# Filler matmuls on the tensor engine around its semaphore waits, from the memory projections to the start of the expert loop

A Trainium2 kernel in raw Bass, reviewed for correctness before it was run.

## The reference

~~~python
import jax, jax.numpy as jnp
from jax import lax
import numpy as np
D_MODEL = 1024
BATCH = 1
SEQ = 256
DEPTH = 1
DEC_BATCH = 8
DEC_SEQ = 1
PAST_LEN = 2048
PAGE_SIZE = 128
HEAD_DIM = 64
ATTN_WIDTH = D_MODEL // 2
ATTN_HEADS = ATTN_WIDTH // HEAD_DIM
IDX_HEADS = 8
IDX_DIM = 64
TOPK_MAX = 256
Q_BLOCK = 128
POOL_WIDTH = D_MODEL - ATTN_WIDTH
POOL_WINDOWS = (2, 4, 8, 16)
POOL_GROUPS = len(POOL_WINDOWS)
POOL_CG = POOL_WIDTH // POOL_GROUPS
POOL_MAX = max(POOL_WINDOWS)
MIX_WIDTH = ATTN_WIDTH + POOL_WIDTH
IN_SPLITS = (ATTN_WIDTH, HEAD_DIM, HEAD_DIM, POOL_WIDTH, IDX_HEADS * IDX_DIM, IDX_DIM, IDX_HEADS)
IN_WIDTH = sum(IN_SPLITS)
N_MEM = 256
MEM_HEADS = 4
MEM_HEAD_DIM = D_MODEL // 8
N_EXPERTS = 32
TOP_K = 4
D_FF = D_MODEL
SWIGLU_LIMIT = 7.0
SWIGLU_ALPHA = 1.702
ROPE_THETA = 10000.0
EPS = 1e-6
NEG = -1e30
kernel_name = 'hymba_dsa_pool_moe_decode_step'
def rms_norm(x, g):
    xf = x.astype(jnp.float32)
    y = xf * lax.rsqrt(jnp.mean(xf * xf, axis=-1, keepdims=True) + EPS)
    return (y * g.astype(jnp.float32)).astype(x.dtype)
def rope(x, pos):
    half = x.shape[-1] // 2
    inv = ROPE_THETA ** (-jnp.arange(half, dtype=jnp.float32) / half)
    ang = pos.astype(jnp.float32)[:, None] * inv[None, :]
    shape = (1, x.shape[1]) + (1,) * (x.ndim - 3) + (half,)
    cos = jnp.cos(ang).reshape(shape)
    sin = jnp.sin(ang).reshape(shape)
    x1 = x[..., :half].astype(jnp.float32)
    x2 = x[..., half:].astype(jnp.float32)
    return jnp.concatenate([x1 * cos - x2 * sin, x2 * cos + x1 * sin], axis=-1).astype(x.dtype)
def project_in(xn, w_in, pos):
    Bn, Tn = xn.shape[:2]
    z = jnp.einsum('btd,dn->btn', xn, w_in)
    cuts = [int(c) for c in np.cumsum(IN_SPLITS)[:-1]]
    q, k, v, u, qi, ki, wi = jnp.split(z, cuts, axis=-1)
    q = rope(q.reshape(Bn, Tn, ATTN_HEADS, HEAD_DIM), pos)
    k = rope(k, pos)
    qi = rope(qi.reshape(Bn, Tn, IDX_HEADS, IDX_DIM), pos)
    ki = rope(ki, pos)
    return q, k, v, u, qi, ki, wi
def indexer_scores(qi, wi, ki, pos_q, pos_k):
    s = jnp.einsum('bqhd,bsd->bqhs', qi, ki).astype(jnp.float32) * (IDX_DIM ** -0.5)
    w = wi.astype(jnp.float32) * (IDX_HEADS ** -0.5)
    score = jnp.einsum('bqh,bqhs->bqs', w, jax.nn.relu(s))
    return jnp.where(pos_k[None, None, :] <= pos_q[None, :, None], score, NEG)
def attend_selected(q, ksel, vsel, valid):
    logits = jnp.einsum('bqhd,bqkd->bqhk', q, ksel).astype(jnp.float32) * (HEAD_DIM ** -0.5)
    logits = jnp.where(valid[:, :, None, :], logits, NEG)
    p = jax.nn.softmax(logits, axis=-1)
    return jnp.einsum('bqhk,bqkd->bqhd', p.astype(vsel.dtype), vsel)
def gather_rows(rows, idx):
    return jax.vmap(lambda r, i: r[i])(rows, idx)
def dsa_prompt(q, k, v, qi, ki, wi):
    Bn, Tn = q.shape[:2]
    topk = min(TOPK_MAX, Tn // 4)
    pos_k = jnp.arange(Tn, dtype=jnp.int32)
    def block(start):
        qb = lax.dynamic_slice_in_dim(q, start, Q_BLOCK, axis=1)
        qib = lax.dynamic_slice_in_dim(qi, start, Q_BLOCK, axis=1)
        wib = lax.dynamic_slice_in_dim(wi, start, Q_BLOCK, axis=1)
        pos_q = start + jnp.arange(Q_BLOCK, dtype=jnp.int32)
        score = indexer_scores(qib, wib, ki, pos_q, pos_k)
        _, sel = lax.top_k(score, topk)
        valid = sel <= pos_q[None, :, None]
        return attend_selected(qb, gather_rows(k, sel), gather_rows(v, sel), valid)
    starts = jnp.arange(Tn // Q_BLOCK, dtype=jnp.int32) * Q_BLOCK
    out = lax.map(block, starts)
    return out.transpose(1, 0, 2, 3, 4).reshape(Bn, Tn, ATTN_WIDTH)
def dsa_sample(q, k_new, v_new, qi, ki_new, wi, cache_k, cache_v, cache_idx_k, page_table):
    DB, DS = q.shape[:2]
    past = page_table.shape[1] * PAGE_SIZE
    L = past + DS
    topk = min(TOPK_MAX, L // 4)
    ki_past = cache_idx_k[page_table].reshape(DB, past, IDX_DIM)
    ki_all = jnp.concatenate([ki_past, ki_new.astype(ki_past.dtype)], axis=1)
    pos_q = past + jnp.arange(DS, dtype=jnp.int32)
    pos_k = jnp.arange(L, dtype=jnp.int32)
    score = indexer_scores(qi, wi, ki_all, pos_q, pos_k)
    _, sel = lax.top_k(score, topk)
    valid = sel <= pos_q[None, :, None]
    is_past = sel < past
    psel = jnp.minimum(sel, past - 1)
    phys = jax.vmap(lambda pt, i: pt[i])(page_table, psel // PAGE_SIZE)
    off = psel % PAGE_SIZE
    nsel = jnp.clip(sel - past, 0, DS - 1)
    ksel = jnp.where(is_past[..., None], cache_k[phys, off], gather_rows(k_new, nsel).astype(cache_k.dtype))
    vsel = jnp.where(is_past[..., None], cache_v[phys, off], gather_rows(v_new, nsel).astype(cache_v.dtype))
    return attend_selected(q, ksel, vsel, valid).reshape(DB, DS, ATTN_WIDTH)
def pool_mixer(u, prefix, pos, pool_w, pool_scale):
    Bn, Tn, C = u.shape
    P = prefix.shape[1]
    buf = jnp.concatenate([prefix, u.astype(prefix.dtype)], axis=1)
    cs = jnp.cumsum(buf.astype(jnp.float32), axis=1)
    cs = jnp.pad(cs, ((0, 0), (1, 0), (0, 0)))
    end = P + 1 + jnp.arange(Tn)
    groups = []
    for g, w in enumerate(POOL_WINDOWS):
        lo, hi = g * POOL_CG, (g + 1) * POOL_CG
        s = cs[:, end, lo:hi] - cs[:, end - w, lo:hi]
        cnt = jnp.minimum(w, pos + 1).astype(jnp.float32)
        groups.append(s / cnt[None, :, None])
    pooled = jnp.stack(groups, axis=2) - u.astype(jnp.float32).reshape(Bn, Tn, POOL_GROUPS, POOL_CG)
    y = jnp.einsum('btgc,gce->btge', pooled.astype(u.dtype), pool_w).reshape(Bn, Tn, C) * pool_scale
    return y, buf[:, -(POOL_MAX - 1):]
def mem_kv(mem, w_mk, w_mv):
    return jnp.einsum('bmd,dhe->bmhe', mem, w_mk), jnp.einsum('bmd,dhe->bmhe', mem, w_mv)
def mem_attend(xn, mk, mv, w_mq, w_mo):
    q = jnp.einsum('btd,dhe->bthe', xn, w_mq)
    logits = jnp.einsum('bthe,bmhe->bhtm', q, mk).astype(jnp.float32) * (MEM_HEAD_DIM ** -0.5)
    p = jax.nn.softmax(logits, axis=-1)
    o = jnp.einsum('bhtm,bmhe->bthe', p.astype(mv.dtype), mv)
    return jnp.einsum('bthe,hed->btd', o, w_mo)
def moe(tok, router_w, router_b, w_up, b_up, w_down, b_down):
    logits = (tok @ router_w + router_b).astype(jnp.float32)
    vals, idx = lax.top_k(logits, TOP_K)
    gates = jax.nn.softmax(vals, axis=-1)
    combine = jnp.sum(jax.nn.one_hot(idx, N_EXPERTS, dtype=jnp.float32) * gates[..., None], axis=1)
    def expert(acc, xs):
        wu, bu, wd, bd, c = xs
        h = tok @ wu + bu
        gate = jnp.minimum(h[:, :D_FF], SWIGLU_LIMIT)
        up = jnp.clip(h[:, D_FF:], -SWIGLU_LIMIT, SWIGLU_LIMIT)
        act = gate * jax.nn.sigmoid(SWIGLU_ALPHA * gate) * (up + 1.0)
        out = act @ wd + bd
        return acc + c[:, None] * out.astype(jnp.float32), None
    acc0 = jnp.zeros(tok.shape, jnp.float32)
    acc, _ = lax.scan(expert, acc0, (w_up, b_up, w_down, b_down, combine.T))
    return acc.astype(tok.dtype)
def setup_inputs(seed: int = 0) -> dict:
    key = jax.random.key(seed)
    ks = jax.random.split(key, 32)
    n_pages = PAST_LEN // PAGE_SIZE
    n_used = DEC_BATCH * n_pages
    n_pool = n_used + n_used // 4
    f32 = jnp.float32
    def nrm(k, shape, scale=1.0):
        return jax.random.normal(k, shape, f32) * scale
    def gain(k, shape):
        return 1.0 + 0.05 * jax.random.normal(k, shape, f32)
    page_table = jax.random.permutation(ks[0], n_pool)[:n_used].reshape(DEC_BATCH, n_pages).astype(jnp.int32)
    return {
        'x_prompt': nrm(ks[1], (BATCH, SEQ, D_MODEL)),
        'x_sample': nrm(ks[2], (DEC_BATCH, DEC_SEQ, D_MODEL)),
        'mem_prompt': nrm(ks[3], (BATCH, N_MEM, D_MODEL)),
        'cache_k': nrm(ks[4], (DEPTH, n_pool, PAGE_SIZE, HEAD_DIM)),
        'cache_v': nrm(ks[5], (DEPTH, n_pool, PAGE_SIZE, HEAD_DIM)),
        'cache_idx_k': nrm(ks[6], (DEPTH, n_pool, PAGE_SIZE, IDX_DIM)),
        'state_pool': nrm(ks[7], (DEPTH, DEC_BATCH, POOL_MAX - 1, POOL_WIDTH)),
        'cache_mem_k': nrm(ks[8], (DEPTH, DEC_BATCH, N_MEM, MEM_HEADS, MEM_HEAD_DIM)),
        'cache_mem_v': nrm(ks[9], (DEPTH, DEC_BATCH, N_MEM, MEM_HEADS, MEM_HEAD_DIM)),
        'page_table': page_table,
        'norm_mix': gain(ks[10], (DEPTH, D_MODEL)),
        'w_in': nrm(ks[11], (DEPTH, D_MODEL, IN_WIDTH), D_MODEL ** -0.5),
        'pool_w': nrm(ks[12], (DEPTH, POOL_GROUPS, POOL_CG, POOL_CG), POOL_CG ** -0.5),
        'pool_scale': gain(ks[13], (DEPTH, POOL_WIDTH)),
        'w_o': nrm(ks[14], (DEPTH, MIX_WIDTH, D_MODEL), MIX_WIDTH ** -0.5),
        'norm_mem': gain(ks[15], (DEPTH, D_MODEL)),
        'w_mq': nrm(ks[16], (DEPTH, D_MODEL, MEM_HEADS, MEM_HEAD_DIM), D_MODEL ** -0.5),
        'w_mk': nrm(ks[17], (DEPTH, D_MODEL, MEM_HEADS, MEM_HEAD_DIM), D_MODEL ** -0.5),
        'w_mv': nrm(ks[18], (DEPTH, D_MODEL, MEM_HEADS, MEM_HEAD_DIM), D_MODEL ** -0.5),
        'w_mo': nrm(ks[19], (DEPTH, MEM_HEADS, MEM_HEAD_DIM, D_MODEL), (MEM_HEADS * MEM_HEAD_DIM) ** -0.5),
        'norm_ffn': gain(ks[20], (DEPTH, D_MODEL)),
        'router_w': nrm(ks[21], (DEPTH, D_MODEL, N_EXPERTS), D_MODEL ** -0.5),
        'router_b': nrm(ks[22], (DEPTH, N_EXPERTS), 0.01),
        'w_up': nrm(ks[23], (DEPTH, N_EXPERTS, D_MODEL, 2 * D_FF), D_MODEL ** -0.5),
        'b_up': nrm(ks[24], (DEPTH, N_EXPERTS, 2 * D_FF), 0.01),
        'w_down': nrm(ks[25], (DEPTH, N_EXPERTS, D_FF, D_MODEL), D_FF ** -0.5),
        'b_down': nrm(ks[26], (DEPTH, N_EXPERTS, D_MODEL), 0.01),
        'norm_final': gain(ks[27], (D_MODEL,)),
    }
def reference(x_prompt, x_sample, mem_prompt, cache_k, cache_v, cache_idx_k, state_pool,
              cache_mem_k, cache_mem_v, page_table, norm_mix, w_in, pool_w, pool_scale, w_o,
              norm_mem, w_mq, w_mk, w_mv, w_mo, norm_ffn, router_w, router_b, w_up, b_up,
              w_down, b_down, norm_final):
    B, T = x_prompt.shape[:2]
    DB, DS = x_sample.shape[:2]
    past = page_table.shape[1] * PAGE_SIZE
    pos_p = jnp.arange(T, dtype=jnp.int32)
    pos_s = past + jnp.arange(DS, dtype=jnp.int32)
    h_p, h_s = x_prompt, x_sample
    k_p_l, v_p_l, ki_p_l, pool_p_l, mk_p_l, mv_p_l = [], [], [], [], [], []
    k_s_l, v_s_l, ki_s_l, pool_s_l = [], [], [], []
    for l in range(DEPTH):
        q, k, v, u, qi, ki, wi = project_in(rms_norm(h_p, norm_mix[l]), w_in[l], pos_p)
        attn = dsa_prompt(q, k, v, qi, ki, wi)
        prefix = jnp.zeros((B, POOL_MAX - 1, POOL_WIDTH), u.dtype)
        pool, pool_state = pool_mixer(u, prefix, pos_p, pool_w[l], pool_scale[l])
        h_p = h_p + jnp.einsum('btc,cd->btd', jnp.concatenate([attn, pool], axis=-1), w_o[l])
        k_p_l.append(k)
        v_p_l.append(v)
        ki_p_l.append(ki)
        pool_p_l.append(pool_state)
        q, k, v, u, qi, ki, wi = project_in(rms_norm(h_s, norm_mix[l]), w_in[l], pos_s)
        attn = dsa_sample(q, k, v, qi, ki, wi, cache_k[l], cache_v[l], cache_idx_k[l], page_table)
        pool, pool_state = pool_mixer(u, state_pool[l], pos_s, pool_w[l], pool_scale[l])
        h_s = h_s + jnp.einsum('btc,cd->btd', jnp.concatenate([attn, pool], axis=-1), w_o[l])
        k_s_l.append(k)
        v_s_l.append(v)
        ki_s_l.append(ki)
        pool_s_l.append(pool_state)
        mk, mv = mem_kv(mem_prompt, w_mk[l], w_mv[l])
        h_p = h_p + mem_attend(rms_norm(h_p, norm_mem[l]), mk, mv, w_mq[l], w_mo[l])
        h_s = h_s + mem_attend(rms_norm(h_s, norm_mem[l]), cache_mem_k[l], cache_mem_v[l], w_mq[l], w_mo[l])
        mk_p_l.append(mk)
        mv_p_l.append(mv)
        tok = jnp.concatenate([rms_norm(h_p, norm_ffn[l]).reshape(B * T, -1),
                               rms_norm(h_s, norm_ffn[l]).reshape(DB * DS, -1)], axis=0)
        ffn = moe(tok, router_w[l], router_b[l], w_up[l], b_up[l], w_down[l], b_down[l])
        h_p = h_p + ffn[:B * T].reshape(h_p.shape)
        h_s = h_s + ffn[B * T:].reshape(h_s.shape)
    y_prompt = rms_norm(h_p, norm_final)
    y_sample = rms_norm(h_s, norm_final)
    new_k_p = jnp.stack(k_p_l)
    new_v_p = jnp.stack(v_p_l)
    new_idx_k_p = jnp.stack(ki_p_l)
    new_pool_p = jnp.stack(pool_p_l)
    new_mem_k_p = jnp.stack(mk_p_l)
    new_mem_v_p = jnp.stack(mv_p_l)
    new_k_s = jnp.stack(k_s_l)
    new_v_s = jnp.stack(v_s_l)
    new_idx_k_s = jnp.stack(ki_s_l)
    new_pool_s = jnp.stack(pool_s_l)
    return (y_prompt, y_sample, new_k_p, new_v_p, new_idx_k_p, new_pool_p, new_mem_k_p, new_mem_v_p, new_k_s, new_v_s, new_idx_k_s, new_pool_s)
_drawn_inputs = setup_inputs
def setup_inputs(seed=0):
    import zlib
    import numpy as np
    out = dict(_drawn_inputs(seed))
    spreads = {}
    factors = {'norm_mem': 3.632, 'b_up': 8.0, 'b_down': 8.0}
    for name, (base, spread) in spreads.items():
        noise = np.random.default_rng([zlib.crc32(name.encode()), seed]).standard_normal(out[name].shape)
        drawn = base * np.exp(spread * noise) if base else spread * noise
        out[name] = __import__('jax').numpy.asarray(drawn.astype(out[name].dtype))
    for name, factor in factors.items():
        out[name] = (out[name] * factor).astype(out[name].dtype)
    return out
~~~

## The kernel before

This version passed the check below.

Parts that the change does not touch are left out, as marked.

~~~python
from contextlib import ExitStack
import numpy as np
import concourse.bass as bass
from concourse import mybir
ALU = mybir.AluOpType
ACT = mybir.ActivationFunctionType
F32 = mybir.dt.float32
BF16 = mybir.dt.bfloat16
I32 = mybir.dt.int32
AX = mybir.AxisListType
P = 128
D = 1024
KD = D // P
TP = 256
TS = 8
NT = TP + TS
ROWS = [128, 128, TS]
HD = 64
NH = 8
IN_W = 1736
Z_FIRST = [13, 9, 10, 11, 12, 4, 0]
ROPED = (13, 9, 10, 11, 12, 4, 0, 1, 2, 3)
PAST = 2048
PAGE = 128
NPG = PAST // PAGE
NKEY = PAST + 1
TOPK_P = 64
TOPK_S = 256
POOL_W = (2, 4, 8, 16)
NM = 256
MH = 4
NE = 32
TOPE = 4
DFF = D
SLOTS = 64
MAX_J = (NT + SLOTS - 1) // SLOTS
LIST = 64
BIG = 1.0e30
FMAX = 3.0e38
EPS = 1e-6
ROUNDS = [28, 24, 20, 16, 12, 8, 4, 0]
UNIT = 2048
BODY = 10
PARTS = 6
RING = 10
def shape_constants():
# ... lines 47 to 52 left out
    cos, sin = np.cos(ang).astype(np.float32), np.sin(ang).astype(np.float32)
    c["ident"] = np.eye(P)
    c["swap"] = np.eye(P)[p ^ half]
    c["cos"] = cos.T[p % half]
# ... lines 57 to 60 left out
    c["invcnt"] = np.stack([np.tile(1.0 / np.minimum(w, np.arange(16) + 1), (P, 1)) for w in POOL_W], 1)
# ... lines 62 to 76 left out
    c["head_of_row"] = ew
    mb = np.zeros((P, 2, 8))
    ws = np.zeros((P, 2, P))
    eb = np.zeros((P, 2, P))
    for s in range(2):
        for q in range(P):
            mb[q, s, 4 * s + b4[q]] = 1
            if 8 <= j[q] < 16:
                ws[q, s, p // 16 == 4 * s + b4[q]] = 1
        for q in range(P):
            if j[q] < 8:
                eb[(4 * s + b4[q]) * 16, s, q] = BIG
    c["sample_of_row"] = mb
    c["score_rows"] = ws
    c["spread_rows"] = eb
    c["iota64"] = np.tile(np.arange(SLOTS), (P, 1))
    c["before"] = (p[:, None] < p[None, :])
    c["experts"] = np.tile(np.arange(NE), (P, MAX_J - 1))
    c["bases"] = np.tile(np.repeat(np.arange(1, MAX_J) * SLOTS, NE), (P, 1))
    c["item_no"] = (p - (NE - 1))[:, None]
    c["first_items"] = np.where(p < NE, p, 0)[:, None]
    c["part32"] = np.tile((p % 32)[:, None], (1, SLOTS))
# ... lines 99 to 103 left out
GROUPS = {
    "first": ["ident", "swap", "cos", "sin", "invcnt", "state_window", "block16", "steps", "head_of_row",
              "sample_of_row", "diag8"],
    "causal": ["causal0", "causal1"],
# ... lines 108 to 121 left out
def psum_jobs():
# ... lines 123 to 140 left out
    js += [("pT", 0, 0, g) for g in range(2)] + [("mk", 0)]
    js += [("mb", c, s) for c in range(4) for s in range(2)] + [("mbn",)]
    js += [("pT", 1, kt, g) for kt in range(2) for g in range(2)]
    js += [("pv", 0), ("pv", 1)]
# ... lines 145 to 164 left out
def build(nc, ins, outs, consts, ybuf):
# ... lines 166 to 170 left out
    with ExitStack() as ctx:
        sems = {}
        def S(name):
            if name not in sems:
                sems[name] = ctx.enter_context(nc.semaphore(name))
            return sems[name]
        SHIFT = 8
        NMISC = 16344
        mem = ctx.enter_context(nc.sbuf_tensor("mem", [P, 18 * UNIT + NMISC], F32))
# ... lines 180 to 203 left out
        where, width = const_layout()
        group_at = {"first": top[0], "causal": home(12) + 2048, "rows": home(4) + IN_W, "spread": home(5) + IN_W}
        misc(width["first"])
        def const(name, *dims):
            g, a, n = where[name]
            v = at(group_at[g] + a, n)
            if dims:
                v = v.rearrange("p (a b) -> p a b", b=dims[-1])
            return v
        ident = const("ident")
        hT = misc(KD, NT)
        qT_off = top[0]
# ... lines 216 to 223 left out
        UT = misc(4, 16 + NT)
# ... lines 225 to 241 left out
        QB = misc(TS, 32)
        KN = misc(TS)
# ... lines 244 to 253 left out
        vflat_off = top[0]
        group_at["late"] = vflat_off
        vflat = misc(512)
        pnew = misc(2, P)
# ... lines 258 to 271 left out
        KT = [unit(8, P, 32), unit(10, P, 32)]
# ... lines 273 to 276 left out
        LG = at(0, 2, NKEY)
        XS = at(2 * NKEY, NKEY)
        ZS = at(3 * NKEY, NKEY)
        RL = at(3 * NKEY, 2, 512)
# ... lines 281 to 293 left out
        PBZ = at(home(15) + 256, 2, TS, 32)
        QMZ = at(temp_off, MH, TS, 32)
# ... lines 296 to 298 left out
        etab = at(UT_off, D)
        xe = at(group_at["first"] + P, 512)
        xeT = at(group_at["first"] + P + 512, 4, P)
        gate_b = at(temp_off, 512)
        sig_b = at(temp_off + 512, 512)
# ... lines 304 to 325 left out
        ST = misc(NT)
# ... lines 327 to 341 left out
        psum = ctx.enter_context(nc.psum_tensor("psum", [P, 8 * 512], F32))
        banks = [psum[:, b * 512:(b + 1) * 512] for b in range(8)]
        jobs = psum_jobs()
        number = {j: n for n, j in enumerate(jobs)}
        assert len(number) == len(jobs)
        def take(pe, *job):
            n = number[job]
            if n >= 8:
                pe.wait_ge(S(f"drained{n % 8}"), n // 8)
            return banks[n % 8]
        def filled(*job):
            return S(f"filled{number[job] % 8}")
        def drained(*job):
            return S(f"drained{number[job] % 8}")
        def result(eng, *job):
            n = number[job]
            eng.wait_ge(S(f"filled{n % 8}"), n // 8 + 1)
            return banks[n % 8]
        def wait_drained(eng, *job):
            n = number[job]
# ... lines 362 to 365 left out
        WS = const("score_rows", 2, P)
# ... lines 367 to 402 left out
        def _(sp):
            def load(dst, src, name):
                sp.dma_start(dst, src).then_inc(S(name), 16)
            first = group_at["first"]
            load(at(first, P), consts["first"][:, 0:P], "ident_in")
            for t in range(2):
                load(x_nat[:, t, :], x_prompt[0, t * P:(t + 1) * P, :], "x_in")
# ... lines 410 to 414 left out
            for k in range(KD):
                load(w_in_sb[k], w_in[0, k * P:(k + 1) * P, :], f"w_in{k}")
                if k == 5:
                    for g in ("rows", "spread"):
                        load(at(group_at[g], width[g]), consts[g], "row_tables_in")
                if k == 1:
                    load(at(first + P, width["first"] - P), consts["first"][:, P:], "consts_in")
            load(at(group_at["causal"], width["causal"]), consts["causal"], "causal_in")
            load(stn[0:120, :], state_pool[0].rearrange("b r c -> (b r) c"), "state_in")
            load(pw_sb, pool_w[0].rearrange("g c e -> c g e"), "pool_w_in")
# ... lines 425 to 440 left out
            wait_filled(sp, "spv")
            load(at(group_at["late"], width["late"]), consts["late"], "late_tables_in")
            wait_filled(sp, "spo")
            load(km_raw, cache_mem_k[0].rearrange("b (t p) h e -> p b t (h e)", p=P), "km_in")
# ... lines 445 to 552 left out
            pool.memset(ST, 0.0).then_inc(S("st_zero"), 1)
            wait_drained(pool, "rl")
            pool.memset(outb, 0.0).then_inc(S("rows_zero"), 1)
            pool.wait_ge(S("rows_zero"), 1)
            pool.dma_start(outb[0:NE, :], b_down[0]).then_inc(S("down_bias_in"), 16)
            pool.wait_ge(S("stored_small"), 16 * 11)
            pool.wait_ge(S("stored_mk"), 32)
            pool.wait_ge(S("stored_un"), 32)
        @block.tensor
        def _(pe):
            def done(ins, *job):
                ins.then_inc(filled(*job), 1)
            pe.wait_ge(S("ident_in"), 16)
            pe.wait_ge(S("x_in"), 48)
            for k in range(KD):
                b = take(pe, "xT", k)
                for t in range(3):
                    r = ROWS[t]
                    ins = pe.transpose(b[:, t * P:t * P + r], x_nat[0:r, t, k * P:(k + 1) * P], ident[0:r, 0:r])
                done(ins, "xT", k)
            pe.wait_ge(S("gains_in"), 64)
            b = take(pe, "gainT")
            done(pe.transpose(b[:, 0:28], gn[0:28, :], ident[0:28, 0:28]), "gainT")
            b = take(pe, "rs")
            pe.wait_ge(S("ones_set"), 1)
            pe.wait_ge(S("xdiag_ready"), 3)
            for r in range(3):
                w = ROWS[r]
                ins = pe.matmul(b[:, r * P:r * P + w], ones[0:w, :], xdiag[0:w, r, 0:w], start=True, stop=True)
            done(ins, "rs")
            def sum_squares(n):
                b = take(pe, "ss", n)
                pe.wait_ge(S("squares_added"), (n - 1) * (KD - 2))
                pe.matmul(b[:, 0:NT], ones, xnT[:, 0, :], start=True, stop=False)
                pe.wait_ge(S("squares"), (n - 1) * KD)
                done(pe.matmul(b[:, 0:NT], ones, xnT[:, KD - 1, :], start=False, stop=True), "ss", n)
            def z_rows(b, m, k):
                w = min(P, IN_W - m * P)
                return pe.matmul(b[0:w, 0:NT], w_in_sb[k][:, m * P:m * P + w], xnT[:, k, :],
                                 start=(k == 0), stop=(k == KD - 1))
            def z_tile(m):
                b = take(pe, "z", m)
                for k in range(KD):
                    ins = z_rows(b, m, k)
                done(ins, "z", m)
            def swap_halves(m):
                w = 64 if m in (4, 13) else P
                b = take(pe, "sw", m)
                wait_drained(pe, "z", m)
                if m == 13:
                    pe.wait_ge(S("consts_in"), 16)
                done(pe.matmul(b[0:w, 0:NT], const("swap")[0:w, 0:w], roped(m), start=True, stop=True), "sw", m)
            zb = [take(pe, "z", m) for m in Z_FIRST]
            for k in range(KD):
                pe.wait_ge(S(f"w_in{k}"), 16)
                pe.wait_ge(S("xn_ready"), k + 1)
                for b, m in zip(zb, Z_FIRST):
                    ins = z_rows(b, m, k)
                    if k == KD - 1:
                        done(ins, "z", m)
            def head_products(tag, qq, lo, hi, t, gs=(0, 1)):
# ... lines 614 to 625 left out
            def turn_keys(i):
# ... lines 627 to 630 left out
                for j in range(4):
                    ins = pe.transpose(b[:, j * P:(j + 1) * P], both[:, (4 * i + j) % 32, :], ident)
                done(ins, "kt", i)
            def sample_logits(c):
# ... lines 635 to 651 left out
            def turn_values(i):
# ... lines 653 to 656 left out
                for j in range(4):
                    ins = pe.transpose(b[:, j * P:(j + 1) * P], v_raw[:, :, 4 * i + j], ident)
                done(ins, "vt", i)
            def count(r):
                b = take(pe, "cnt", r)
                pe.wait_ge(S("enough"), r + 1)
# ... lines 663 to 669 left out
            for t in range(3):
                ins = pe.transpose(b[0:ROWS[t], t * 72:(t + 1) * 72], kiT[0:72, t * P:t * P + ROWS[t]],
                                   ident[0:72, 0:72])
            done(ins, "kin")
            b = take(pe, "wr")
# ... lines 675 to 689 left out
            for t in range(3):
                ins = pe.transpose(b[0:ROWS[t], t * P:(t + 1) * P], kvT[:, t * P:t * P + ROWS[t]], ident)
            done(ins, "kvn")
            z_tile(5)
# ... lines 694 to 708 left out
            for g in range(4):
                wait_drained(pe, "z", 5 + g)
                ins = pe.transpose(b[0:23, g * P:(g + 1) * P], UT[:, g, 16 + 241:16 + 264], ident)
            done(ins, "un")
            b = take(pe, "st")
# ... lines 714 to 747 left out
            turn_values(1)
            count(0)
            for i in (2, 3, 4):
                turn_values(i)
            count(1)
            head_products("lg", qT, kvT, k2, 1, (0,))
            turn_values(5)
            count(2)
            head_products("lg", qT, kvT, k2, 1, (1,))
            turn_values(6)
            count(3)
            for r in range(4, 7):
                for i in range(3 * r - 5, 3 * r - 2):
                    turn_values(i)
                count(r)
            pe.wait_ge(S("mem_in"), 16)
            for k in range(0, KD, 2):
                b = take(pe, "memT", k)
                for j in range(2):
                    for t in range(2):
                        ins = pe.transpose(b[:, j * 256 + t * P:j * 256 + (t + 1) * P],
                                           mem_nat[:, t, (k + j) * P:(k + j + 1) * P], ident)
                done(ins, "memT", k)
            count(7)
            def turn_probs(t, kt, g):
                b = take(pe, "pT", t, kt, g)
                pe.wait_ge(S("prob_p_ready"), t + 1)
                for i in range(4):
                    ins = pe.transpose(b[:, i * P:(i + 1) * P], prob[t][:, 4 * g + i, kt * P:(kt + 1) * P], ident)
                done(ins, "pT", t, kt, g)
            def memory_product(tag, t, w):
                b = take(pe, tag, t)
                for k in range(KD):
                    ins = pe.matmul(b[:, :], memT[:, k, t * P:(t + 1) * P], w[:, k, :],
                                    start=(k == 0), stop=(k == KD - 1))
                done(ins, tag, t)
            for g in range(2):
                turn_probs(0, 0, g)
            pe.wait_ge(S("w_mk_in"), 16)
            for k in range(0, KD, 2):
                wait_drained(pe, "memT", k)
            memory_product("mk", 0, w_mk_sb)
            pe.wait_ge(S("drop_ready"), 1)
            pe.wait_ge(S("spread_ready"), 1)
            for c in range(4):
                for s in range(2):
                    b = take(pe, "mb", c, s)
                    done(pe.matmul(b[:, :], spread[:, s, :], drop[:, c * 512:(c + 1) * 512], start=True, stop=True),
                         "mb", c, s)
            b = take(pe, "mbn")
            for s in range(2):
                ins = pe.matmul(b[:, s:s + 1], spread[:, s, :], drop[:, PAST:NKEY], start=True, stop=True)
            done(ins, "mbn")
            for kt in range(2):
                for g in range(2):
                    turn_probs(1, kt, g)
            for t in range(2):
                b = take(pe, "pv", t)
                for kt in range(t + 1):
                    for g in range(2):
                        wait_drained(pe, "pT", t, kt, g)
                for pair in range(4):
                    for kt in range(t + 1):
                        for o in range(2):
                            ins = pe.matmul(b[64 * o:64 * o + 64, pair * P:(pair + 1) * P], kvn[:, kt, 64:128],
                                            probT[t][:, kt, 2 * pair + o, :], start=(kt == 0), stop=(kt == t),
                                            skip_group_check=True)
                done(ins, "pv", t)
            pe.wait_ge(S("pooled_ready"), 4)
            pe.wait_ge(S("pooled_s"), 4)
            pe.wait_ge(S("pool_w_in"), 16)
            for g in range(4):
                b = take(pe, "pw", g)
                done(pe.matmul(b[:, 0:NT], pw_sb[:, g, :], pooled[:, g, :], start=True, stop=True), "pw", g)
            memory_product("mk", 1, w_mk_sb)
            for s in range(2):
                pe.wait_ge(S("prob_s_ready"), s + 1)
                for g in range(4):
                    b = take(pe, "spT", s, g)
                    for i in range(4):
                        ins = pe.transpose(b[:, i * P:(i + 1) * P], LG[:, s, (4 * g + i) * P:(4 * g + i + 1) * P], ident)
                    done(ins, "spT", s, g)
            b = take(pe, "spn")
            for s in range(2):
                ins = pe.transpose(b[0:1, s * P:(s + 1) * P], LG[:, s, PAST:NKEY], ident)
            done(ins, "spn")
            b = take(pe, "spv")
# ... lines 835 to 856 left out
            for s in range(2):
                ins = pe.transpose(b[0:HD, s * P:(s + 1) * P], spo[:, s, :], ident)
            done(ins, "spo")
            wait_drained(pe, "spo")
# ... lines 861 to 873 left out
            for g in range(2):
                b = take(pe, "mkT", g)
                for i in range(2):
                    for t in range(2):
                        h = 2 * g + i
                        ins = pe.transpose(b[:, i * NM + t * P:i * NM + (t + 1) * P],
                                           mknat[:, t, h * P:(h + 1) * P], ident)
                done(ins, "mkT", g)
            sum_squares(2)
# ... lines 883 to 905 left out
            for i in range(16):
                b = take(pe, "ckT", i)
                n = i // 2
                for j in range(2):
                    h = 2 * (i % 2) + j
                    for t in range(2):
                        ins = pe.transpose(b[:, j * NM + t * P:j * NM + (t + 1) * P],
                                           km_raw[:, n, t, h * P:(h + 1) * P], ident)
                done(ins, "ckT", i)
            b = take(pe, "sml")
# ... lines 916 to 923 left out
            for t in range(2):
                for m in range(2):
                    b = take(pe, "mpT", t, m)
                    pe.wait_ge(S("mprob_ready"), t + 1)
                    for h in range(MH):
                        ins = pe.transpose(b[:, h * P:(h + 1) * P], mprob[:, t, h * NM + m * P:h * NM + (m + 1) * P],
                                           ident)
                    done(ins, "mpT", t, m)
            b = take(pe, "smT")
            pe.wait_ge(S("smp_ready"), 1)
            for m in range(2):
                ins = pe.transpose(b[:, m * P:(m + 1) * P], smp[:, m * P:(m + 1) * P], ident)
            done(ins, "smT")
            for h in range(MH):
# ... lines 938 to 944 left out
                done(ins, "mpv", h)
            wait_drained(pe, "smT")
            pe.wait_ge(S("vm_in"), 16)
            for s in range(2):
                b = take(pe, "smv", s)
                for m in range(2):
                    for b4 in range(4):
                        n = 4 * s + b4
                        ins = pe.matmul(b[32 * b4:32 * b4 + 32, :], PBZ[:, m, n, :], vm[:, n, m, :],
                                        start=(m == 0), stop=(m == 1), skip_group_check=True)
                done(ins, "smv", s)
            for s in range(2):
                b = take(pe, "omt", s)
                wait_drained(pe, "smv", s)
                for h in range(MH):
                    ins = pe.transpose(b[:, h * P:(h + 1) * P], os_[:, s, h * P:(h + 1) * P], ident)
                done(ins, "omt", s)
            for h in range(MH):
                wait_drained(pe, "mpv", h)
            for s in range(2):
                wait_drained(pe, "omt", s)
            pe.wait_ge(S("w_mo_in"), 16)
            for m in range(KD):
                b = take(pe, "mo", m)
                for h in range(MH):
                    ins = pe.matmul(b[:, 0:NT], w_mo_sb[:, h, m * P:(m + 1) * P], omT[:, h, :],
                                    start=(h == 0), stop=(h == MH - 1))
                done(ins, "mo", m)
            sum_squares(3)
            b = take(pe, "rl")
            pe.wait_ge(S("router_in"), 32)
            for r in range(3):
                for k in range(KD):
                    if r == 0:
                        pe.wait_ge(S("xn_ready"), 2 * KD + k + 1)
                    ins = pe.matmul(b[0:ROWS[r], r * NE:(r + 1) * NE], xnT[:, k, r * P:r * P + ROWS[r]], rw_sb[:, k, :],
                                    start=(k == 0), stop=(k == KD - 1))
            done(ins, "rl")
            for r in range(3):
                for g in range(2):
                    b = take(pe, "xr", r, g)
                    for i in range(4):
                        k = 4 * g + i
                        ins = pe.transpose(b[0:ROWS[r], i * P:(i + 1) * P], xnT[:, k, r * P:r * P + ROWS[r]], ident)
                    done(ins, "xr", r, g)
            b = take(pe, "pos")
            pe.wait_ge(S("masks_ready"), 1)
            for r in range(3):
                for r2 in range(r):
                    pe.matmul(b[0:ROWS[r], r * NE:(r + 1) * NE], ones[:, 0:ROWS[r]], maskr[:, r2, :],
                              start=(r2 == 0), stop=False)
                pe.matmul(b[0:ROWS[r], r * NE:(r + 1) * NE], const("before")[0:ROWS[r], 0:ROWS[r]],
                          maskr[0:ROWS[r], r, :], start=(r == 0), stop=True)
            for r in range(3):
                ins = pe.matmul(b[:, 96:128], ones[0:ROWS[r], :], maskr[0:ROWS[r], r, :], start=(r == 0), stop=(r == 2))
            done(ins, "pos")
            psx, psx_t, psa_t, psh0, psh1, pso, psy0, psy1 = banks
            pss_t = psa_t
            held = number[("pos",)] % 8
            assert held in (5, 6, 7)
            gate_bank, item_bank = [banks[n] for n in (2, 5, 6, 7) if n != held][:2]
            for n in range(8):
                if n != held:
                    last = max(v for v in number.values() if v % 8 == n)
                    pe.wait_ge(S(f"drained{n}"), last // 8 + 1)
            def gather_prompts(nth):
                pe.wait_ge(S("slots_ready"), nth)
                for r in range(2):
                    for o in range(2):
                        pe.matmul(psx[64 * o:64 * o + 64, :], slot_of[:, r, :], xn01[:, r, o * 512:(o + 1) * 512],
                                  start=(r == 0), stop=False, skip_group_check=True)
            def gather_samples_and_bias():
                for o in range(2):
                    for g, ps in enumerate((psh0, psh1)):
                        rows = slice(32 + 32 * g, 64 + 32 * g)
                        pe.matmul(ps[64 * o:64 * o + 64, :], esel[rows, :], ybias[rows, o * 512:(o + 1) * 512],
                                  start=True, stop=False, skip_group_check=True)
                for o in range(2):
                    ins = pe.matmul(psx[64 * o:64 * o + 64, :], slot_of[0:TS, 2, :],
                                    etab[0:TS, o * 512:(o + 1) * 512], start=False, stop=True, skip_group_check=True)
                ins.then_inc(S("xe_full"), 1)
            def turn_tokens(nth):
                pe.wait_ge(S("xe_copied"), nth)
                for c in range(4):
                    ins = pe.transpose(psx_t[:, c * P:(c + 1) * P], xe[:, c * P:(c + 1) * P], ident)
                ins.then_inc(S("xet_full"), 1)
            def turn_slots(src):
                for r in range(3):
                    w = ROWS[r]
                    ins = pe.transpose(psa_t[:, r * P:r * P + w], src[0:w, r, :], ident[0:w, 0:w])
                ins.then_inc(S("st_full"), 1)
            def turn_activations():
                for c in range(4):
                    ins = pe.transpose(psa_t[:, c * P:(c + 1) * P], sig_b[:, c * P:(c + 1) * P], ident)
                ins.then_inc(S("actt_full"), 1)
            spread_banks = (psy0, psy1, psx, psx_t)
# ... lines 1041 to 1115 left out
            def turn_residual(r, half):
                w, ps = ROWS[r], tiles[r][0]
                for k in range(4 * half, 4 * half + 4):
                    pe.matmul(ps[0:w, k * P:(k + 1) * P], hT[:, k, r * P:r * P + w], ident,
                              start=(k % 4 == 0), stop=False, skip_group_check=True)
            def spread_before_last(r, half):
# ... lines 1122 to 1133 left out
                        if (g, k) == (0, 7):
                            ins.then_inc(S("gate_full"), 1)
                    ins.then_inc(S("part_read" if part < 3 else "up_full"), 1)
                    if part == 0:
                        pe.wait_ge(S("gated_ready"), n + 1)
                        turn_slots(gated)
                        for half in range(2):
                            turn_residual(0, half)
                    elif part == 1:
                        for half in range(2):
                            turn_residual(1, half)
                        pe.wait_ge(S("st_copied"), pair + 2)
                        turn_slots(gated_l)
                    elif part == 2:
                        pe.wait_ge(S("rows_out"), n + 1)
                        pe.wait_ge(S("rows_out2"), n + 1)
                        for r in range(2):
                            for half in range(2):
                                spread_before_last(r, half)
                pe.wait_ge(S("gate_ready"), n + 1)
                turn_residual(2, 0)
                spread_before_last(2, 0)
                pe.wait_ge(S("st_copied"), pair + 3)
                pe.wait_ge(S("act_ready"), n + 1)
                turn_activations()
                turn_residual(2, 1)
                spread_before_last(2, 1)
                pe.wait_ge(S("actt_copied"), n + 1)
                down_part(j, 1, 0, (0, 1, 2, 3))
                down_part(j, 1, 1, (4, 5, 6, 7))
            gather_prompts(1)
            pe.wait_ge(S("expert_bias_in"), 32)
            gather_samples_and_bias()
            pe.wait_ge(S("items_found"), 2)
            pe.matmul(item_bank[:, 0:LIST], ones, diag_e, start=True, stop=True)
            pe.matmul(item_bank[:, 128:128 + LIST], ones, diag[:, 0:LIST], start=True, stop=True
                      ).then_inc(S("items_spread"), 1)
            turn_tokens(1)
            pe.wait_ge(S("gates_ready"), 1)
            for r in range(3):
                ins = pe.transpose(gate_bank[0:NE, r * P:r * P + ROWS[r]], meta[0:ROWS[r], r, 1, :],
                                   ident[0:ROWS[r], 0:ROWS[r]])
            ins.then_inc(S("gates_turned"), 1)
            pe.wait_ge(S("down_bias_in"), 16)
            wait_drained(pe, "pos")
            pe.wait_ge(S("st_copied"), 1)
            pe.wait_ge(S("list_ready"), 3)
            loops = pe.value_load(n_loops[0:1, :], min_val=3, max_val=5)
            with pe.Fori(0, loops) as j:
                for i in range(BODY):
                    expert(j, i, j * BODY + i, j * (BODY // 2) + i // 2)
            expert(loops, 0, loops * BODY, loops * (BODY // 2))
            last_expert(loops, loops * BODY + 1, loops * (BODY // 2))
            pe.wait_ge(S("rows_out"), loops * BODY + 3)
            pe.wait_ge(S("st_copied"), loops * (BODY // 2) + 3)
            for ps, r in tiles:
                w = ROWS[r]
                for o in range(2):
                    ins = pe.matmul(ps[0:w, o * 512:(o + 1) * 512], ST_l[64 * o:64 * o + 64, r * P:r * P + w],
                                    outb_l[64 * o:64 * o + 64, :], start=False, stop=True, skip_group_check=True)
                ins.then_inc(S("y_sum"), 1)
        @block.scalar
        def _(act):
            def copy(out, in_, *job):
                ins = act.activation(out, in_, ACT.Copy)
                if job:
                    ins.then_inc(drained(*job), 1)
                return ins
            def squares(n, tag):
                act.activation(stat[:, 60:61], stat[:, 61:62], ACT.Sqrt)
                for m in range(KD):
                    wait_drained(act, tag, m)
                    act.activation(xnT[:, m, :], hT[:, m, :], ACT.Square).then_inc(S("squares"), 1)
            def root(n):
                b = result(act, "ss", n)
# ... lines 1209 to 1415 left out
            def copy_tokens(nth):
                act.wait_ge(S("xe_full"), nth)
                act.activation(xe, banks[0][:, :], ACT.Copy).then_inc(S("xe_copied"), 1)
            def copy_turned(nth):
                act.wait_ge(S("xet_full"), nth)
                act.activation(xeT.rearrange("p c q -> p (c q)"), banks[1][:, :], ACT.Copy).then_inc(S("xet_copied"), 1)
            act.wait_ge(S("top_ready"), 1)
            for r in range(3):
# ... lines 1424 to 1428 left out
            act.wait_ge(S("st_zero"), 1)
            gate_bank = [banks[n] for n in (2, 5, 6, 7) if n != number[("pos",)] % 8][0]
            act.activation(ST[0:NE, :], gate_bank[0:NE, 0:NT], ACT.Copy).then_inc(S("st_copied"), 1)
            act.wait_ge(S("list_ready"), 3)
            loops = act.value_load(n_loops[0:1, :], min_val=3, max_val=5)
            def turn_out(dst, n):
                act.wait_ge(S("st_full"), n + 1)
                act.activation(dst, banks[2][:, 0:NT], ACT.Copy).then_inc(S("st_copied"), 1)
            def expert(b, n, pair, last):
                if last:
# ... lines 1439 to 1442 left out
                act.wait_ge(S("actt_full"), n + 1)
                act.activation(actT.rearrange("p c q -> p (c q)"), banks[2], ACT.Copy).then_inc(S("actt_copied"), 1)
                if not last:
                    copy_tokens(n + 2)
# ... lines 1447 to 1449 left out
                if not last:
                    act.wait_ge(S("down_full"), n + 1)
                    act.activation(outb[64 * b:64 * b + 64, 512:1024], banks[5][64:128, :], ACT.Copy
                                   ).then_inc(S("rows_out2"), 1)
            with act.Fori(0, loops) as j:
# ... lines 1455 to 1469 left out
        def _(dve):
# ... lines 1471 to 1514 left out
            for r in range(3):
                dve.tensor_scalar(xdiag[:, r, :], ident, stat[:, 56 + r:57 + r], None, ALU.mult
                                  ).then_inc(S("xdiag_ready"), 1)
            for k in range(1, KD, 2):
# ... lines 1519 to 1702 left out
            for c in range(4):
                for s in range(2):
                    b = result(dve, "mb", c, s)
                    v = LG[:, s, c * 512:(c + 1) * 512]
                    dve.scalar_tensor_tensor(out=v, in0=v, scalar=HD ** -0.5, in1=b[:, :], op0=ALU.mult, op1=ALU.add
                                             ).then_inc(drained("mb", c, s), 1)
            b = result(dve, "mbn")
            v = LG[:, :, PAST:NKEY].rearrange("p s o -> p (s o)")
# ... lines 1711 to 1713 left out
            for s in range(2):
                for c in range(4):
                    wait_drained(dve, "mb", c, s)
                dve.tensor_reduce(stat[:, s:s + 1], LG[:, s, :], AX.X, ALU.max, negate=True).then_inc(S("max_s"), 1)
            for s in range(2):
# ... lines 1719 to 1855 left out
            link(dve.scalar_tensor_tensor(out=stat[:, 41:42], in0=stat[:, 42:43], scalar=1.0e6, in1=stat[:, 41:42],
                                          op0=ALU.mult, op1=ALU.add))
            dve.tensor_scalar(diag_e, ident[:, 0:LIST], stat[:, 40:41], None, ALU.mult).then_inc(S("items_found"), 1)
            dve.tensor_scalar(diag, ident, stat[:, 41:42], None, ALU.mult).then_inc(S("items_found"), 1)
            dve.tensor_copy(n_loops, stat[:, 43:44]).then_inc(S("list_ready"), 1)
            dve.wait_ge(S("items_spread"), 1)
            b = [banks[n] for n in (2, 5, 6, 7) if n != number[("pos",)] % 8][1]
            dve.tensor_copy(item_e[0:1, :], b[0:1, 0:LIST]).then_inc(S("list_ready"), 1)
            dve.tensor_copy(item_x, b[:, 0:LIST]).then_inc(S("dve_step"), step())
# ... lines 1865 to 1893 left out
            def activate(n):
                dve.wait_ge(S("gate_full"), n + 1)
                dve.tensor_scalar(gate_b, banks[3], 7.0, None, ALU.min).then_inc(S("gate_ready"), 1)
                dve.wait_ge(S("gate_ready"), n + 1)
                dve.wait_ge(S("sig_ready"), n + 1)
# ... lines 1899 to 1906 left out
            def expert(b, n, pair):
# ... lines 1908 to 1918 left out
                dve.wait_ge(S("down_full"), n + 1)
                dve.tensor_copy(outb[64 * b:64 * b + 64, 0:512], banks[5][0:64, :]).then_inc(S("rows_out"), 1)
            dve.wait_ge(S("list_ready"), 3)
            take_item(1, 0)
# ... lines 1923 to 1941 left out
            dve.wait_ge(S("down_full"), loops * BODY + 1)
            dve.tensor_copy(outb[0:64, 0:512], banks[5][0:64, :]).then_inc(S("rows_out"), 1)
            activate(loops * BODY + 1)
            dve.wait_ge(S("down_full"), loops * BODY + 2)
            dve.tensor_copy(outb_l, banks[5]).then_inc(S("rows_out"), 1)
            dve.wait_ge(S("gain_fin_in"), 16)
            for r, lo in enumerate((0, 6, 3)):
# ... lines 1949 to 1954 left out
_INS = ["x_prompt", "x_sample", "mem_prompt", "cache_k", "cache_v", "cache_idx_k", "state_pool", "cache_mem_k",
        "cache_mem_v", "page_table", "norm_mix", "w_in", "pool_w", "pool_scale", "w_o", "norm_mem", "w_mq", "w_mk",
        "w_mv", "w_mo", "norm_ffn", "router_w", "router_b", "w_up", "b_up", "w_down", "b_down", "norm_final"]
_OUTS = [(1, TP, D), (TS, 1, D), (1, 1, TP, HD), (1, 1, TP, HD), (1, 1, TP, HD), (1, 1, 15, 512),
         (1, 1, NM, MH, P), (1, 1, NM, MH, P), (1, TS, 1, HD), (1, TS, 1, HD), (1, TS, 1, HD), (1, TS, 15, 512)]
def kernel(**inputs):
# ... lines 1961 to 1964 left out
    for name in _INS:
        a = np.ascontiguousarray(inputs[name])
        arrays[f"in_{name}_dram"] = a
        ins.append(nc.dram_tensor(f"in_{name}_dram", a.shape, mybir.dt.from_np(a.dtype), kind="ExternalInput").ap())
    tables = shape_constants()
    for g, names in GROUPS.items():
        a = np.ascontiguousarray(np.concatenate([tables[n] for n in names], axis=1))
        arrays[f"table_{g}_dram"] = a
        consts[g] = nc.dram_tensor(f"table_{g}_dram", a.shape, F32, kind="ExternalInput").ap()
    for i, shape in enumerate(_OUTS):
        outs.append(nc.dram_tensor(f"out_{i}_dram", shape, F32, kind="ExternalOutput").ap())
    ybuf = nc.dram_tensor("expert_rows", (2 * TOPE * NT, 512), F32, kind="Internal").ap()
# ... lines 1977 to 1980 left out
~~~

## The change

The tensor engine waits in several places for masks, router weights, sorted items and gates, and its clock can fall back while it idles. A helper `spin` issues a few 512-column matmuls of the identity against the resident constant table, so that the array stays busy through those waits. Results go to a PSUM bank that the next job overwrites with `start=True`, or to `spin_bank`, the one bank unused between the routing jobs and the expert loop. No semaphore counts change and no filler result is read.

~~~diff
--- before.py
+++ after.py
@@ -579,8 +579,11 @@
             for r in range(3):
                 w = ROWS[r]
                 ins = pe.matmul(b[:, r * P:r * P + w], ones[0:w, :], xdiag[0:w, r, 0:w], start=True, stop=True)
             done(ins, "rs")
+            def spin(b, count):
+                for _ in range(count):
+                    pe.matmul(b[:, :], ident, at(group_at["first"], 512), start=True, stop=True)
             def sum_squares(n):
                 b = take(pe, "ss", n)
                 pe.wait_ge(S("squares_added"), (n - 1) * (KD - 2))
                 pe.matmul(b[:, 0:NT], ones, xnT[:, 0, :], start=True, stop=False)
@@ -786,8 +789,9 @@
             pe.wait_ge(S("w_mk_in"), 16)
             for k in range(0, KD, 2):
                 wait_drained(pe, "memT", k)
             memory_product("mk", 0, w_mk_sb)
+            spin(take(pe, "mb", 0, 0), 3)
             pe.wait_ge(S("drop_ready"), 1)
             pe.wait_ge(S("spread_ready"), 1)
             for c in range(4):
                 for s in range(2):
@@ -971,8 +975,9 @@
                                     start=(h == 0), stop=(h == MH - 1))
                 done(ins, "mo", m)
             sum_squares(3)
             b = take(pe, "rl")
+            spin(b, 3)
             pe.wait_ge(S("router_in"), 32)
             for r in range(3):
                 for k in range(KD):
                     if r == 0:
@@ -987,8 +992,9 @@
                         k = 4 * g + i
                         ins = pe.transpose(b[0:ROWS[r], i * P:(i + 1) * P], xnT[:, k, r * P:r * P + ROWS[r]], ident)
                     done(ins, "xr", r, g)
             b = take(pe, "pos")
+            spin(b, 2)
             pe.wait_ge(S("masks_ready"), 1)
             for r in range(3):
                 for r2 in range(r):
                     pe.matmul(b[0:ROWS[r], r * NE:(r + 1) * NE], ones[:, 0:ROWS[r]], maskr[:, r2, :],
@@ -1001,9 +1007,9 @@
             psx, psx_t, psa_t, psh0, psh1, pso, psy0, psy1 = banks
             pss_t = psa_t
             held = number[("pos",)] % 8
             assert held in (5, 6, 7)
-            gate_bank, item_bank = [banks[n] for n in (2, 5, 6, 7) if n != held][:2]
+            gate_bank, item_bank, spin_bank = [banks[n] for n in (2, 5, 6, 7) if n != held]
             for n in range(8):
                 if n != held:
                     last = max(v for v in number.values() if v % 8 == n)
                     pe.wait_ge(S(f"drained{n}"), last // 8 + 1)
@@ -1160,11 +1166,13 @@
                 spread_before_last(2, 1)
                 pe.wait_ge(S("actt_copied"), n + 1)
                 down_part(j, 1, 0, (0, 1, 2, 3))
                 down_part(j, 1, 1, (4, 5, 6, 7))
+            spin(spin_bank, 2)
             gather_prompts(1)
             pe.wait_ge(S("expert_bias_in"), 32)
             gather_samples_and_bias()
+            spin(spin_bank, 1)
             pe.wait_ge(S("items_found"), 2)
             pe.matmul(item_bank[:, 0:LIST], ones, diag_e, start=True, stop=True)
             pe.matmul(item_bank[:, 128:128 + LIST], ones, diag[:, 0:LIST], start=True, stop=True
                       ).then_inc(S("items_spread"), 1)
@@ -1174,8 +1182,9 @@
                 ins = pe.transpose(gate_bank[0:NE, r * P:r * P + ROWS[r]], meta[0:ROWS[r], r, 1, :],
                                    ident[0:ROWS[r], 0:ROWS[r]])
             ins.then_inc(S("gates_turned"), 1)
             pe.wait_ge(S("down_bias_in"), 16)
+            spin(spin_bank, 2)
             wait_drained(pe, "pos")
             pe.wait_ge(S("st_copied"), 1)
             pe.wait_ge(S("list_ready"), 3)
             loops = pe.value_load(n_loops[0:1, :], min_val=3, max_val=5)
~~~

## The check

The check is the build for the chip, then a run in the instruction-level simulator with its race detector on. The run must end, and the outputs must be finite and agree with the reference within bounds. The ways it can end:

A. it passes
B. a data race: two accesses to the same memory (SBUF, PSUM or DRAM) that nothing orders, a PSUM bank conflict among them
C. a semaphore race: a wait that different increments can meet, or an increment or clear that is not ordered with a wait and can change what the wait sees
D. deadlock or hang: instructions wait on each other for ever, whether the build finds the cycle, the simulator stops, or the run times out
E. NaN or inf turns up in an output or on the way
F. wrong values: finite, but they differ from the reference by more than the check allows
G. a read of memory that was never written or still holds another tile's data, or an access out of bounds
H. the build refuses the kernel: no space, an operand or instruction that the hardware rules do not allow, or a check of the builder such as low-precision accumulation
I. the chip stops the program with an error

## The review, before the run

**SBUF operand of `spin`.** It reads `ident` and `at(group_at["first"], 512)`, which is columns first+0 to first+511. That range holds `ident` (128), `swap` (128) and the first 256 columns of `cos`. The table arrives by two DMAs. The tensor engine has waited for both, `ident_in` at its start and `consts_in` in `swap_halves(13)`, so the early reads are initialised and finite.

The region does not stay constant. `xe = at(group_at["first"] + P, 512)` occupies first+128 to first+639. The overlap with the spin operand is first+128 to first+511, 384 columns on all 128 partitions. The writer of `xe` is the scalar engine: `act.wait_ge(S("xe_full"), nth)`, then `act.activation(xe, banks[0][:, :], ACT.Copy)`. Each spin has to be ordered against that write.

- `mb`, `rl`, `pos` and the `spin(spin_bank, 2)` before `gather_prompts(1)`: all precede, on the tensor engine, the matmul that carries `ins.then_inc(S("xe_full"), 1)`. Matmuls complete in program order, so these reads end before the first `xe` write. Safe.
- `spin(spin_bank, 1)` after `gather_samples_and_bias()`: that call ends by raising `xe_full` to 1, which releases the first token copy. The spin matmul comes next in the tensor stream and reads 384 columns that the copy overwrites. The next wait there is `items_found`, raised by the vector engine, and it says nothing about the copy. The wait that does, `xe_copied` in `turn_tokens(1)`, comes after the spin.
- `spin(spin_bank, 2)` after `gates_turned`: the stream has passed `xe_copied >= 1`, and the second copy needs `xe_full >= 2`, raised later. Safe.

**Could something else order the fifth spin before the copy?** The only tensor increment between it and `turn_tokens(1)` is `items_spread`, which the vector engine awaits. The scalar engine would have to wait on a vector signal raised after that, before its first copy. Its visible `list_ready` wait of 3 comes later, after the gate copy that feeds `st_copied`. The few hidden scalar lines after `top_ready` must contain the first copy, since `turn_tokens(1)` needs it. Nothing shown suggests such an extra wait. Discarding the product does not help: the read itself is unordered with the write.

**PSUM.**
- `take(pe, "mb", 0, 0)` runs twice but only waits, and for the `mb` job `filled` is raised only by `done`. The real matmul overwrites with `start=True`.
- In the `rl` and `pos` banks, real groups also begin with `start=True`. The Trainium skill's page "PSUM — Partial Sum Buffer" says this clears the written bits of the bank over the touched quadrants, so filler data cannot be added in.
- `held` is 5, 6 or 7, so the filtered list has exactly three entries and the unpacking works. `spin_bank` is bank 7 or 6, while gate and item use the first two entries. The loop over `drained{n}` orders its earlier readers, and no engine shown reads it before the loop.
- `gather_prompts` opens bank 0 and the bias matmuls open banks 3 and 4; the fillers touch none of these open groups.

**Semaphores and deadlock.** No increments are added. The earlier `take` for `mb` waits on a drain the stream needed anyway, before any further tensor work, so no cycle appears.

**Shapes and dtype.** The filler is 128×128 by 128×512 fp32 into one bank, the output shape `memory_product` already uses. `ident` inside both operands is only read.

**Numerics.** No filler output reaches a result, so values should be unaffected even by a torn read.

**Least trusted place:** `spin(spin_bank, 1)` directly after `gather_samples_and_bias()`, a tensor read of `xe` bytes against the scalar write that `xe_full` has just released.

Chances: A 6, B 87, C 1, D 1, E 1, F 1, G 2, H 1, I 0.

Forecast: B.

## The result

The version failed with a data race.

~~~text
RaceCondition: Single-core race (core 0)
WRITE(mem) without proper synchronization with prior op READ(mem) which is PE instruction #1101, but this WRITE is only synchronized with PE instructions through #1100.
Prior Instruction I-2569 :  PE Matmult out=[dt.float32@psum_set+3584:[[4096, 128], [1, 512]]] in=[dt.float32@mem_set+41096:[[53208, 128], [1, 512]], dt.float32@mem_set+41096:[[53208, 128], [1, 128]]] start_tensor_calc=True stop_tensor_calc=True tile_size=(128, 128) tile_position=(0, 0) 
Current Instruction I-4227 : ACT Activation wait:S[xe_full]>=1 out=[dt.float32@mem_set+41224:[[53208, 128], [1, 512]]] in=[dt.float32@psum_set:[[4096, 128], [1, 512]], 0, 1, 0] func=ActivationFunctionType.Copy  update:S[xe_copied]++1
~~~

## The repair

A later version passed the same check. Against the failing version:

~~~diff
--- before.py
+++ after.py
@@ -576,19 +576,20 @@
             b = take(pe, "rs")
             pe.wait_ge(S("ones_set"), 1)
             pe.wait_ge(S("xdiag_ready"), 3)
             for r in range(3):
                 w = ROWS[r]
                 ins = pe.matmul(b[:, r * P:r * P + w], ones[0:w, :], xdiag[0:w, r, 0:w], start=True, stop=True)
             done(ins, "rs")
             def spin(b, count):
                 for _ in range(count):
-                    pe.matmul(b[:, :], ident, at(group_at["first"], 512), start=True, stop=True)
+                    pe.matmul(b[:, :].rearrange("p (c q) -> p c q", c=4), ident,
+                              ident.unsqueeze(1).to_broadcast([P, 4, P]), start=True, stop=True)
             def sum_squares(n):
                 b = take(pe, "ss", n)
                 pe.wait_ge(S("squares_added"), (n - 1) * (KD - 2))
                 pe.matmul(b[:, 0:NT], ones, xnT[:, 0, :], start=True, stop=False)
                 pe.wait_ge(S("squares"), (n - 1) * KD)
                 done(pe.matmul(b[:, 0:NT], ones, xnT[:, KD - 1, :], start=False, stop=True), "ss", n)
             def z_rows(b, m, k):
                 w = min(P, IN_W - m * P)
                 return pe.matmul(b[0:w, 0:NT], w_in_sb[k][:, m * P:m * P + w], xnT[:, k, :],
~~~

## Why

**The fault.** `spin` reads `at(group_at["first"], 512)` as its moving operand. The same storage is reused later: `xe = at(group_at["first"] + P, 512)`. The two ranges share columns first+128 to first+511, which is 384 columns on all 128 partitions.

The tool's addresses agree with this. The matmul reads 512 elements from `mem_set+41096`, and the activation writes 512 elements from `mem_set+41224`. The difference is 128, which is `P`.

**The order of events.** On the tensor engine, `gather_samples_and_bias()` ends with `ins.then_inc(S("xe_full"), 1)`. The added `spin(spin_bank, 1)` is the next tensor instruction, followed by `pe.wait_ge(S("items_found"), 2)`.

On the scalar engine, the first `copy_tokens` waits for `xe_full` to reach 1 and then writes `xe`. The message prints this wait as `wait:S[xe_full]>=1`. That increment covers tensor work up to the matmul carrying it and nothing after.

This fits the numbers in the message: the write is synchronized through #1100, and the read is #1101, one instruction later. The output address `psum_set+3584` is 7 × 512, so the filler wrote bank 7. That is `spin_bank` when `held` is 5 or 6.

Nothing holds the scalar write back until the filler has finished reading. The wait that does tie the two engines, `pe.wait_ge(S("xe_copied"), nth)` in `turn_tokens`, comes after the filler. It also points the other way: it delays the tensor engine until the copy is done.

**Why the other fillers are not in the message.** The calls on `mb`, `rl`, `pos` and the first `spin(spin_bank, 2)` all precede the `xe_full` increment in the tensor stream, so that increment covers them. The last `spin(spin_bank, 2)` follows `turn_tokens(1)`. It therefore runs after the first copy and before any later raise of `xe_full`. Its read is ordered on both sides, though by then 384 of the 512 columns it reads hold token data rather than the table.

**The repair.** The operand becomes `ident.unsqueeze(1).to_broadcast([P, 4, P])`, the 128 identity columns read four times. That is first+0 to first+127, and `xe` starts at first+128, so the matmul and the activation no longer share a byte. This cures the fault. The filler still runs unordered against the copy, but the two now touch different memory. `ident` has to stay intact anyway, because `turn_tokens` and later transposes still read it.

The other changed line, `b[:, :].rearrange("p (c q) -> p c q", c=4)`, only gives the output the same 4 × 128 shape as the new operand. It still names the same 512 columns of the bank. No wait, semaphore or call site changed, and every `spin` call gets the new operand although only one needed it.

**What stays open.** The detector stopped at its first report, so that run alone does not show whether another fault lay behind it. The repaired version's pass shows that none remained within the check. Moving that single `spin` ahead of `gather_samples_and_bias()`, or dropping it, should also remove the overlap in time; not run. Whether the fillers gain any speed is not shown.

## On a chip

On a chip the two engines would really be unordered here, but wrong output is unlikely: the filler only reads, the scalar write still lands, and the product goes to bank 7, which no code shown reads before the expert loop takes it over. This rests on the code shown; some uses of that bank are in lines left out, and no chip run is shown.

## The review in hindsight

The forecast was right, and so was the place. The deciding step was to compare the operand range of `spin` with every other name for the same storage, which turned up `xe` and the 384 shared columns. The review then checked each call against the release of that storage. It found that only the call directly after `gather_samples_and_bias()` comes after the `xe_full` increment and before the `xe_copied` wait.

It also separated a discarded product from an unordered read, which kept the harmless result from closing the question. It left `spin_bank` as 7 or 6; the message settles it as bank 7. The possible extra scalar wait in left-out lines was named as an open point, and the message closes it: the write is synchronized with the tensor engine only through #1100, which the wait on `xe_full` accounts for.

## What to carry to other kernels

An added instruction whose result is thrown away still reads its operands, so find every name that aliases those bytes and every engine that overwrites them. A semaphore increment says nothing of work after the instruction that carries it; anything inserted just after it is unordered with whatever the increment releases, unless another wait orders the two. For filler work, look for an operand whose bytes nothing overwrites while the filler can still run, as the repair did with the identity, and check the bank it writes as well.
